# A change to a kernel

A Trainium2 kernel in raw Bass. Each change is traced through the code before it is run; then its result is given, and at the end why.

## The inputs

From the reference program:

~~~python
D_MODEL = 1024
BATCH = 1
SEQ = 1024
DEPTH = 1
DEC_BATCH = 1
DEC_SEQ = 32
PAST_LEN = 256
CHUNK = 64
Q_BLOCK = 128
SB_HEADS = 8
SB_HEAD_DIM = 64
SB_WIDTH = SB_HEADS * SB_HEAD_DIM
MLA_HEADS = 8
MLA_NOPE_DIM = 64
MLA_ROPE_DIM = 32
MLA_V_DIM = 64
MLA_Q_LORA = 384
MLA_KV_LORA = 256
MLA_WIDTH = MLA_HEADS * MLA_V_DIM
ROPE_THETA = 10000.0
PEER_HEADS = 8
PEER_N_KEYS = 128
PEER_N_EXPERTS = PEER_N_KEYS * PEER_N_KEYS
PEER_TOPK = 16
PEER_KEY_DIM = 256
PEER_HALF = PEER_KEY_DIM // 2
PEER_BLOCK = 128
ALPHA = (2.0 * DEPTH) ** 0.25
BETA = (8.0 * DEPTH) ** -0.25
EPS = 1e-5
NEG_INF = -1e30
IN_SIZES = (SB_WIDTH, SB_WIDTH, SB_WIDTH, MLA_Q_LORA, MLA_KV_LORA, MLA_ROPE_DIM, D_MODEL, D_MODEL)
IN_SPLITS = tuple(int(s) for s in np.cumsum(IN_SIZES)[:-1])
IN_WIDTH = int(sum(IN_SIZES))
kernel_name = "hybrid_stickbreak_mla_peer_stream_step"
~~~

The reference program's inputs, by name, type and shape:

~~~text
x_prompt: float32 [1, 1024, 1024]
x_sample: float32 [1, 32, 1024]
cache_sb_k: float32 [1, 1, 256, 8, 64]
cache_sb_v: float32 [1, 1, 256, 8, 64]
cache_mla_ckv: float32 [1, 1, 256, 256]
cache_mla_kpe: float32 [1, 1, 256, 32]
w_in: float32 [1, 1024, 4256]
q_norm_g: float32 [1, 384]
w_uq: float32 [1, 384, 768]
kv_norm_g: float32 [1, 256]
w_uk: float32 [1, 256, 512]
w_uv: float32 [1, 256, 512]
w_oa: float32 [1, 512, 1024]
w_ob: float32 [1, 512, 1024]
w_out: float32 [1, 1024, 1024]
ln1_g: float32 [1, 1024]
ln1_b: float32 [1, 1024]
peer_wq: float32 [1, 1024, 2048]
peer_sub_keys: float32 [1, 8, 2, 128, 128]
peer_u: float32 [1, 16384, 1024]
peer_v: float32 [1, 16384, 1024]
ln2_g: float32 [1, 1024]
ln2_b: float32 [1, 1024]
~~~

## The kernel

This version passes the check below. Parts that the changes do not touch are left out, as marked.

~~~python
from contextlib import ExitStack
import concourse.bass as bass
from concourse import mybir
F32 = mybir.dt.float32
BF16 = mybir.dt.bfloat16
U32 = mybir.dt.uint32
ALU = mybir.AluOpType
ACT = mybir.ActivationFunctionType
AX = mybir.AxisListType.X
P = 128
D = 1024
KC = D // P
# ... lines 13 to 16 left out
HEADS, HD = 8, 64
SBW = HEADS * HD
QL, KVL, RD = 384, 256, 32
QC, VC = QL // P, KVL // P
MD = HD + RD
CHUNK = 64
PKEYS, TOPK, EXPERTS = 128, 16, 128 * 128
# ... lines 24 to 34 left out
FG = 108512
# ... lines 36 to 42 left out
    def at(self, name, offset, shape, dtype=F32):
        return self.nc.alloc_sbuf_tensor_at(name, shape, dtype, offset=self.BASE + offset)
class Group:
    def __init__(self, n, tiles):
# ... lines 47 to 49 left out
        self.at, self.width = {}, 0
        for t in tiles:
            self.at[t] = self.width
            self.width += rows_of(t)
        self.old = P * self.prompt[0]
        self.past = self.old + self.width
# ... lines 56 to 62 left out
def sems(nc, stack, *names, ids=None):
    return [stack.enter_context(nc.semaphore(n, num=None if ids is None else next(ids))) for n in names]
def banks(nc, stack, name, n):
    return [stack.enter_context(nc.psum_tensor(f"{name}{i}", [P, 512], F32)) for i in range(n)]
def hybrid_stream_step(nc, a):
# ... lines 68 to 71 left out
    a["peer_scores"] = nc.dram_tensor("peer_scores", ((TILES + 1) * HEADS, P, 2 * PKEYS), F32).ap()
    a["dense_hT"] = nc.dram_tensor("dense_hT", (P, KC, P * DENSE), F32).ap()
# ... lines 74 to 79 left out
    m["far"] = mem.at("far_mask", 2048, [P, P])
    m["eps"] = mem.at("epsilon", 2560, [P, 1])
    m["iota_u"] = mem.at("rank_iota_u", 2624, [P, TOPK], U32)
    m["iota"] = mem.at("rank_iota", 2688, [P, TOPK])
    m["token_u"] = mem.at("dense_token_u", 2752, [P, DENSE], U32)
    m["token"] = mem.at("dense_token", 2784, [P, DENSE])
    m["zero"] = mem.at("zeros", 4064, [P, 1024])
    m["dense_hT_in"] = mem.at("dense_hT", FG + 38912, [P, KC, P * DENSE])
    m["key_columns"] = [mem.at(f"key_columns{i}", FG + 51200 + 4096 * i, [P, KC, P]) for i in range(5)]
# ... lines 89 to 96 stand in the diff
        m["gate_stored"] = sems(nc, s, *[f"gate_stored{i}" for i in range(4)])
        m["h_stored"] = sems(nc, s, "h_stored_a", "h_stored_b")
        m["scores_stored"] = sems(nc, s, *[f"scores_stored{i}" for i in range(SCORE_STAGES)])
        m["keys_in"] = sems(nc, s, *[f"key_columns_in{i}" for i in range(5)])
        bg = Experts(nc, mem, s, a, m)
        spaces = [foreground(mem, g) for g in groups]
        for g in groups:
            f = spaces[g.n]
            project(nc, mem, a, m, f, g, bg, groups[:g.n])
            stick_attend(nc, mem, a, m, f, g, bg, groups[:g.n + 1])
            mla_project(nc, mem, a, m, f, g, bg)
            mla_attend(nc, mem, a, m, f, g, bg)
            merge(nc, mem, a, m, f, g, bg)
# ... lines 110 to 112 left out
def foreground(mem, g):
    n, W, at = g.n, g.width, mem.at
# ... lines 115 to 124 left out
    f["mv"] = at(f"mla_v{n}", FG + 32768, [P, g.key_tiles, SBW])
    f["mqT"] = at(f"mla_qT{n}", FG + 49152, [P, HEADS, W])
    f["obT"] = at(f"mla_outT{n}", FG + 92032, [P, 4, W])
    f["mergedT"] = at(f"mergedT{n}", FG + 24576, [P, KC, W])
    f["w_out"] = at(f"w_out{n}", FG + 36864, [P, KC, D])
    f["ln1_g"] = at(f"ln1_g{n}", FG + 69632, [P, D])
    f["ln1_b"] = at(f"ln1_b{n}", FG + 73728, [P, D])
    f["hT"] = at(f"hT{n}", FG + 86016, [P, KC, W])
    f["xT"] = at(f"xT{n}", FG + 38912, [P, KC, W])
# ... lines 134 to 141 stand in the diff
    NORM_AFTER = 10
    IDS = 192
    SLOTS, FLATS = 22, 8
# ... lines 145 to 154 stand in the diff
        self.nc, self.a, self.m = nc, a, m
        self.ring = mem.at("expert_rows", 4064, [P, self.RING, 2 * D])
        self.h = [mem.at(f"h_tile{i}", 77792 + 4096 * i, [P, D]) for i in range(2)]
        self.acc = [mem.at(f"ff_sum{i}", 85984 + 4096 * i, [P, D]) for i in range(2)]
        self.sc = [mem.at(f"expert_scores{i}", 94176 + 1024 * i, [P, 2, PKEYS]) for i in range(2)]
        at = lambda name, offset, shape, dtype=F32: mem.at(name, 96224 + offset, shape, dtype)
        self.best = at("best", 0, [P, 2, TOPK])
        self.besti = at("best_index", 128, [P, 2, TOPK], U32)
        self.pos = at("pair_position", 384, [P, TOPK], U32)
# ... lines 164 to 168 left out
        self.left = at("scores_left", 1024, [P, 2, PKEYS])
# ... lines 170 to 187 left out
        (self.fine, self.soft, self.shared, self.indexed, self.dotted, self.gelud, self.weighed, self.used, self.sum_set,
         self.step, self.log_done, self.rstd_done, self.bias_done, self.scaled, self.gained, self.y_done) = sems(
            nc, stack, "route_step", "softmax_step", "gates_ready", "index_ready", "dotted", "gelu_done", "coef_done", "place_used", "ff_sum_set",
            "y_step", "y_log", "y_rstd", "y_bias", "y_scaled", "y_gained", "y_done")
        self.got = sems(nc, stack, *[f"place_in{i}" for i in range(self.RING)])
        self.sc_in = sems(nc, stack, "expert_scores_in0", "expert_scores_in1")
        self.h_in = sems(nc, stack, *[f"h_tile_in{i}" for i in range(len(GATHERED))])
        self.y_out = sems(nc, stack, *[f"y_out{i}" for i in range(len(GATHERED))])
        self.added = sems(nc, stack, *[f"gates_added{i}" for i in range(DENSE)])
        self.lay_out()
        self.blocks = 0
        self.table = None
    def lay_out(self):
# ... lines 201 to 216 left out
        for p, (kind, _) in enumerate(self.places):
            total[p % self.RING] += 16 if kind == "row" else 32
# ... lines 219 to 222 left out
        for p, (kind, x) in enumerate(self.places):
            step = x + self.LAG if kind == "row" else self.tile_last[x] + self.LAG + self.NORM_AFTER + 1
# ... lines 225 to 239 left out
        for block, rows, batch, heads, _ in self.SHARES:
# ... lines 241 to 288 left out
    def clear_last(self, pool):
        if self.blocks >= 2:
            pool.sem_clear(self.stage_ids(self.blocks))
    def begin(self, g, stage):
        self.ids = iter(self.stage_ids(self.blocks))
        self.blocks += 1
        self.block = (g, stage)
        self.events = self.beside.get(self.block, [])
        self.at, self.last_part = {"DVE": 0, "ACT": 0}, 0
        self.table = None
    def upto(self, engine, part):
        start, end = self.at[engine], int(len(self.events) * part + 1e-6)
        self.at[engine] = max(start, end)
# ... lines 302 to 309 left out
    def act(self, part):
        for e in self.upto("ACT", self.last_part if part < 1 else 1):
            if e[0] == "rows":
                self.act_rows(self.nc.scalar, range(e[1], e[1] + e[2]))
            elif e[2] == self.SOFTMAX_AFTER:
                self.act_softmax(self.nc.scalar, e[1])
            elif e[2] == self.INDEX_AFTER:
# ... lines 317 to 354 left out
    def fetch(self, pool, p):
        kind, x = self.places[p]
        to = self.ring[:, p % self.RING, :]
        if kind == "gains":
            pool.dma_start(to[:, 0:D], self.a["ln2_g"].partition_broadcast(P)).then_inc(self.got[p % self.RING], 16)
            pool.dma_start(to[:, D:2 * D], self.a["ln2_b"].partition_broadcast(P)).then_inc(self.got[p % self.RING], 16)
# ... lines 361 to 367 left out
        pool.indirect_dma_start(to, None, self.a["experts"], bass.IndirectOffsetOnAxis(ap=index[:, k:k + 1], axis=0)
# ... lines 369 to 390 left out
    def act_softmax(self, act, r):
# ... lines 392 to 394 left out
        elif t != SAMPLE:
# ... lines 396 to 436 left out
    def act_rows(self, act, steps):
# ... lines 438 to 441 left out
        rows = [x for x in steps if x < self.n_rows]
# ... lines 443 to 445 left out
        elif rows:
# ... lines 447 to 540 left out
        before = self.count[r, n] - self.STAGE_OPS[n]
# ... lines 542 to 554 left out
    def stage(self, v, r, n):
# ... lines 556 to 589 left out
        return [v.scalar_tensor_tensor(self.expert[:], self.pick[:, 0, :], float(PKEYS), self.pick[:, 1, :], ALU.mult, ALU.add)]
    def unit_of(self, t, h):
        return self.units.index((GATHERED.index(t), t, h))
def wait_for_scores(engine, m, groups):
    units = HEADS * sum(len(tiles) for tiles in GROUPS[:groups])
    for i in range(SCORE_STAGES):
        if units:
            engine.wait_ge(m["scores_stored"][i], 16 * units // SCORE_STAGES)
def project(nc, mem, a, m, f, g, bg, earlier):
    bg.begin(g.n, "project")
    with ExitStack() as s:
        W = g.width
        xT, w = f["xT"], f["w_in"]
# ... lines 603 to 607 left out
        blocks = [(0, SBW, "q"), (SBW, SBW, "k"), (2 * SBW, SBW, "v"), (c0, QL, "c"),
                  (c0 + QL, KVL + RD, "ckr"), *[(c0 + QL + KVL + RD + 512 * i, 512, "g") for i in range(4)]]
        plan = []
        for b, (_, width, kind) in enumerate(blocks):
            if kind == "v":
                plan += [(b, "v", 0, t) for t in g.tiles]
                continue
            for j in range(width // P):
                plan.append((b, kind[0], P * j, {"c": j + QC * (kind == "ckr")}.get(kind[0], j)))
            if kind == "ckr":
                plan.append((b, "r", KVL, 0))
        N = len(plan)
        on_act = [e[1] != "r" for e in plan]
        freed_by = [sum(1 for k in range(n + 1) if on_act[k] == on_act[n]) for n in range(N)]
        gates_of = [n for n, e in enumerate(plan) if e[1] == "g"]
        acts = lambda b: sum(1 for n in range(last_of[b] + 1) if on_act[n])
        fixed_in, old_in, filled, copied, turned_by, rope_half, kpe_done, made, zeroed = sems(
            nc, s, "fixed_in", "old_keys_in", "p_filled", "p_copied", "p_turned", "p_rope_half", "kpe_done", "const_made", "zeros_set", ids=bg.ids)
        w_in = sems(nc, s, "w_in_a", "w_in_b", ids=bg.ids)
        first_w_in = sems(nc, s, "first_w_in", "rest_of_first_w_in", ids=bg.ids)
        x_in, = sems(nc, s, "x_in", ids=bg.ids)
# ... lines 629 to 634 stand in the diff
            n_old = 0
            wait_for_scores(sp, m, g.n)
            for b, (col, width, kind) in enumerate(blocks):
                if b >= 2:
                    sp.wait_ge(filled, last_of[b - 2] + 1)
                if b == 0 and g.n > 0:
                    continue
                if b == 0:
                    for x in range(width // P):
                        sp.dma_start(w[0][:, :, P * x:P * (x + 1)], w_rows[:, :, P * x:P * (x + 1)]).then_inc(first_w_in[x > 0], 16)
                        if x == 0:
# ... lines 646 to 659 stand in the diff
                        n_old += 2
                    if g.old:
                        sp.dma_start(f["kT"][:, :, 0:g.old], a["out_kT"].rearrange("(k p) t -> p k t", p=P)[:, :, 0:g.old]).then_inc(old_in, 16)
                        sp.dma_start(f["v"][:, 0:g.prompt[0], :], a["out_v"][0:g.old, :].rearrange("(k p) c -> p k c", p=P)).then_inc(old_in, 16)
                        n_old += 2
            sp.wait_ge(copied, acts(1))
            for to, at, n in g.runs:
                sp.dma_start(a["out_kT"].rearrange("(k p) t -> p k t", p=P)[:, :, at:at + n], f["kT"][:, :, g.old + to:g.old + to + n]).then_inc(m["out_stored"], 16)
            sp.wait_ge(copied, acts(2))
# ... lines 669 to 673 left out
            for to, at, n in g.runs:
                sp.dma_start(a["out_kpeT"][:, at:at + n], f["kpeT"][HD:MD, to:to + n]).then_inc(m["out_stored"], 16)
# ... lines 676 to 699 left out
                pool.tensor_copy(m["iota"][:], m["iota_u"][:]).then_inc(made, 1)
                pool.tensor_copy(m["token"][:], m["token_u"][:]).then_inc(made, 1)
                pool.wait_ge(made, 14)
                pool.wait_ge(zeroed, 1)
            bg.pool()
        @block.tensor
        def _(pe):
            seen = 0
            for n, (b, kind, col, j) in enumerate(plan):
# ... lines 709 to 715 stand in the diff
                elif n == 0:
                    pe.wait_ge(first_w_in[0], 16)
                    pe.wait_ge(x_in, 16 * len(g.runs))
                elif n == 1 and g.n == 0:
                    pe.wait_ge(first_w_in[1], 16 * (SBW // P - 1))
                if n >= NB:
                    k = n - NB
                    pe.wait_ge(copied if on_act[k] else turned_by, freed_by[k])
                out = ps[n % NB]
                for k in range(KC):
                    if kind == "v":
                        r = rows_of(j)
                        mm = nc.tensor.matmul(out[0:r, :], xT[:, k, g.at[j]:g.at[j] + r], w[b % 2][:, k, :],
                                              start=(k == 0), stop=(k == KC - 1))
                    elif kind == "r":
                        mm = nc.tensor.matmul(out[HD:HD + 2 * RD, 0:W], w[b % 2][:, k, col:col + 2 * RD], xT[:, k, :],
                                              start=(k == 0), stop=(k == KC - 1))
                    else:
                        mm = nc.tensor.matmul(out[:, 0:W], w[b % 2][:, k, col:col + P], xT[:, k, :],
                                              start=(k == 0), stop=(k == KC - 1))
                mm.then_inc(filled, 1)
        @block.vector
        def _(dve):
            for n, (b, kind, col, j) in enumerate(plan):
                if kind == "r":
                    dve.wait_ge(fixed_in, 32 * len(g.runs))
                    dve.wait_ge(filled, n + 1)
                    nc.vector.tensor_tensor(turned[HD:MD, :], ps[n % NB][HD:MD, 0:W], f["cos"][HD:MD, :], ALU.mult).then_inc(rope_half, 1)
                    nc.vector.tensor_tensor(f["kpeT"][HD:MD, :], ps[n % NB][MD:MD + RD, 0:W], f["sin"][HD:MD, :], ALU.mult).then_inc(turned_by, 1)
                    dve.wait_ge(rope_half, 1)
                    dve.wait_ge(turned_by, 1)
                    nc.vector.tensor_tensor(f["kpeT"][HD:MD, :], f["kpeT"][HD:MD, :], turned[HD:MD, :], ALU.add).then_inc(kpe_done, 1)
                bg.dve((n + 1) / N)
# ... lines 749 to 755 stand in the diff
                act.wait_ge(filled, e + 1)
                src = ps[e % NB]
                if kind == "q":
                    nc.scalar.mul(f["qT"][:, j, :], src[:, 0:W], float(HD) ** -0.5).then_inc(copied, 1)
                elif kind == "k":
                    nc.scalar.copy(f["kT"][:, j, g.old:g.old + W], src[:, 0:W]).then_inc(copied, 1)
                elif kind == "v":
                    r = rows_of(j)
                    nc.scalar.copy(f["v"][0:r, g.slot(j), :], src[0:r, :]).then_inc(copied, 1)
                elif kind == "c":
                    nc.scalar.copy(f["craw"][:, j, :], src[:, 0:W]).then_inc(copied, 1)
                else:
# ... lines 768 to 772 left out
                    for to, at, wide in g.runs:
                        act.dma_start(a["gatesT"][row:row + P, at:at + wide], gate[n % 4][:, to:to + wide]).then_inc(gate_out[n % 4], 16)
# ... lines 775 to 782 left out
def stick_attend(nc, mem, a, m, f, g, bg, upto):
    bg.begin(g.n, "stick")
    with ExitStack() as s:
# ... lines 786 to 800 left out
        Z = 6
        zb = banks(nc, s, f"log_weight_ps{g.n}_", Z)
        ob = banks(nc, s, f"stick_out_ps{g.n}_", 2)
        z_done, abs_done, exp_done, ln_done, sp_done, sp_masked, rest_done, zeroed, s_done, w_done, av_done, o_copied = sems(
            nc, s, "z_done", "abs_done", "exp_neg_abs_done", "ln_done", "sp_done", "sp_masked", "rest_done", "rest_zeroed",
            "log_weight_done", "weight_done", "av_done", "stick_o_copied", ids=bg.ids)
# ... lines 807 to 809 left out
        def scores(u):
            for x in range(4):
                for n in (2 * u, 2 * u + 1):
                    i, nq, key, rows, vt, diag, par, last = items[n]
                    at, half = g.at[i], slice(HD * par, HD * par + HD)
                    mm = nc.tensor.matmul(zb[n % Z][0:rows, nq * x:nq * (x + 1)], f["kT"][half, x, key:key + rows],
                                          f["qT"][half, x, at:at + nq], start=(x == 0), stop=(x == 3), skip_group_check=True)
                    if x == 3:
                        mm.then_inc(z_done, 1)
# ... lines 819 to 833 left out
        def values(u):
            for x in range(4):
                for n in (2 * u, 2 * u + 1):
                    i, nq, key, rows, vt, diag, par, last = items[n]
                    h, half = 2 * x + par, slice(HD * par, HD * par + HD)
                    mm = nc.tensor.matmul(ob[par][half, nq * x:nq * (x + 1)], f["v"][0:rows, vt, HD * h:HD * (h + 1)],
                                          w[n % A][0:rows, nq * x:nq * (x + 1)], start=(diag and x == 0), stop=last,
                                          skip_group_check=True)
                    if x == 3:
                        mm.then_inc(av_done, 1)
# ... lines 844 to 853 left out
        def _(pe):
            for u in range(N // 2 + 3):
# ... lines 856 to 864 left out
                if u < N // 2:
                    if u >= 3:
                        pe.wait_ge(w_done, 2 * u - 4)
                    scores(u)
# ... lines 869 to 921 left out
                        nc.vector.tensor_tensor(v3, v3, m["before"][0:rows, 0:nq].unsqueeze(1).broadcast_to([rows, 4, nq]), ALU.mult).then_inc(sp_masked, 1)
# ... lines 923 to 935 left out
def mla_project(nc, mem, a, m, f, g, bg):
    bg.begin(g.n, "mla_project")
    with ExitStack() as s:
        W, i0 = g.width, 2 * g.n
        lat = f["craw"]
        w_uq = mem.at(f"w_uq{g.n}", FG + 61440, [P, QC, HEADS * MD])
        w_uqs = mem.at(f"w_uq_swapped{g.n}", FG + 70656, [P, QC, HEADS * RD])
# ... lines 943 to 953 left out
        w_in, g_in, old_in, sq_done, ss_done, root_done, inv_done, normed, filled, copied, roped, turned, kpe_in, out_done = sems(
            nc, s, "uw_in", "gain_in", "old_mla_in", "sq_done", "ss_done", "log_done", "inv_done", "normed",
            "m_filled", "m_copied", "m_roped", "m_turned", "m_kpe", "m_out", ids=bg.ids)
        chunks = (range(QC), range(QC, QC + VC))
        squares = [(k, nn) for k in range(2) for nn in chunks[k]]
        plan = []
        for h in range(HEADS):
            if h % 4 == 0:
                plan.append(("s", h // 4, 0, W))
            plan.append(("q", h, 0, W))
        plan += [("k", x, 0, W) for x in range(HEADS // 2)]
        if g.sample:
            plan += [("p", x, 0, PAST) for x in range(HEADS // 2)]
        plan += [("v", t, g.at[t], rows_of(t)) for t in g.tiles]
        if g.sample:
            plan += [("w", x, P * x, P) for x in range(2)]
        N = len(plan)
        kinds = "".join(e[0] for e in plan)
# ... lines 972 to 978 left out
        def _(sp):
            sp.dma_start(gain[:], a["norm_gains"]).then_inc(g_in, 16)
            sp.dma_start(w_uq[:], a["w_uq"].rearrange("(k p) c -> p k c", p=P)).then_inc(w_in, 16)
            sp.dma_start(w_uqs[:], a["w_uq_swapped"].rearrange("(k p) c -> p k c", p=P)).then_inc(w_in, 16)
            sp.dma_start(w_uk[:], a["w_uk"].rearrange("(k p) c -> p k c", p=P)).then_inc(w_in, 16)
            sp.dma_start(w_uv[:], a["w_uv"].rearrange("(k p) c -> p k c", p=P)).then_inc(w_in, 16)
# ... lines 985 to 987 left out
            if g.sample:
                sp.dma_start(past[:], a["past_ckvT"].rearrange("(k p) t -> p k t", p=P)).then_inc(w_in, 16)
# ... lines 990 to 996 left out
            for to, at, n in g.runs:
                sp.dma_start(a["out_ckvT"].rearrange("(k p) t -> p k t", p=P)[:, :, at:at + n], lat[:, QC:QC + VC, to:to + n]).then_inc(out_done, 16)
# ... lines 999 to 1012 left out
        def _(pe):
# ... lines 1014 to 1017 left out
            pe.wait_ge(w_in, 64 + 16 * g.sample)
            pe.wait_ge(normed, len(squares))
            for n, (kind, j, at, width) in enumerate(plan):
                if n >= NB:
                    k = n - NB
                    if kinds[k] == "s":
                        pe.wait_ge(turned, 8 * (plan[k][1] + 1))
# ... lines 1025 to 1029 left out
                if kind in "qs":
                    for k in range(QC):
                        if kind == "q":
                            mm = nc.tensor.matmul(out[0:MD, 0:W], w_uq[:, k, MD * j:MD * (j + 1)], lat[:, k, :],
                                                  start=(k == 0), stop=(k == QC - 1))
                        else:
                            mm = nc.tensor.matmul(out[:, 0:W], w_uqs[:, k, P * j:P * (j + 1)], lat[:, k, :],
                                                  start=(k == 0), stop=(k == QC - 1))
                else:
                    for k in range(VC):
                        latent = past[:, k, at:at + width] if kind in "pw" else lat[:, QC + k, at:at + width]
                        if kind in "kp":
                            mm = nc.tensor.matmul(out[:, 0:width], w_uk[:, k, P * j:P * (j + 1)], latent,
                                                  start=(k == 0), stop=(k == VC - 1))
                        else:
                            mm = nc.tensor.matmul(out[0:width, :], latent, w_uv[:, k, :], start=(k == 0), stop=(k == VC - 1))
                mm.then_inc(filled, 1)
        @block.scalar
        def _(act):
# ... lines 1049 to 1059 left out
            for n, (kind, j, at, width) in enumerate(plan):
                if kind != "s":
                    act.wait_ge(filled, n + 1)
                    if kind == "q":
                        nc.scalar.copy(f["mqT"][0:HD, j, :], ps[n % NB][0:HD, 0:W]).then_inc(copied, 1)
                    elif kind in "kp":
                        key = g.old if kind == "k" else g.past
                        for x in range(2):
                            nc.scalar.copy(f["mkT"][0:HD, 2 * j + x, key:key + width], ps[n % NB][HD * x:HD * (x + 1), 0:width]).then_inc(copied, 1)
                    else:
                        slot = g.slot(j) if kind == "v" else g.key_tiles - 2 + j
                        nc.scalar.copy(f["mv"][0:width, slot, :], ps[n % NB][0:width, :]).then_inc(copied, 1)
                bg.act((n + 1) / N)
        @block.vector
        def _(dve):
# ... lines 1075 to 1080 left out
            for n, (kind, h, at, width) in enumerate(plan):
                if kind == "q":
                    dve.wait_ge(filled, n + 1)
                    if h:
                        dve.wait_ge(roped, h)
                    src, swp, quarter = ps[n % NB], ps[turns[h // 4] % NB], slice(RD * (h % 4), RD * (h % 4 + 1))
# ... lines 1087 to 1091 left out
def mla_attend(nc, mem, a, m, f, g, bg):
    bg.begin(g.n, "mla")
    with ExitStack() as s:
# ... lines 1095 to 1109 left out
        sp = [s.enter_context(nc.psum_tensor(f"score_ps{i0 + i}", [P, 1024], F32)) for i in range(2)]
        tp = s.enter_context(nc.psum_tensor(f"probsT_ps{g.n}", [P, 1024], F32))
        op = s.enter_context(nc.psum_tensor(f"mla_out_ps{g.n}", [P, 512], F32))
        oT = s.enter_context(nc.psum_tensor(f"mla_outT_ps{g.n}", [P, 512], F32))
        s_done, masked, max_done, nm_done, p_done, t_done, t_copied, av_done, inv_done, on_done, oT_done, oT_copied = sems(
            nc, s, "ms_done", "ms_masked", "max_done", "nm_done", "p_done", "t_done", "t_copied", "m_av_done",
            "m_inv", "on_done", "oT_done", "oT_copied", ids=bg.ids)
# ... lines 1117 to 1119 left out
        def _(sp):
# ... lines 1121 to 1123 left out
            for to, at, n in g.runs:
                sp.dma_start(f["gates"][0][:, :, to:to + n], a["gatesT"].rearrange("(g k p) t -> k p g t", g=2, p=P)[0][:, :, at:at + n]).then_inc(m["sig0_in"], 16)
# ... lines 1126 to 1134 left out
        def _(pe):
            for t in range(N + 3):
                if t < N:
# ... lines 1138 to 1142 left out
                    for c in range(0, nk, 512):
                        w = min(512, nk - c)
                        mm = nc.tensor.matmul(sp[t % 2][0:r, c:c + w], f["mqT"][0:MD, h, g.at[i]:g.at[i] + r],
                                              f["mkT"][0:MD, h, first + c:first + c + w], start=True, stop=True)
                    mm.then_inc(s_done, 1)
                n = t - 1
                if 0 <= n < N:
# ... lines 1150 to 1154 left out
                    for x, (off, rows, vt) in enumerate(keys_of(i)[2]):
                        mm = nc.tensor.transpose(tp[0:rows, P * x:P * x + r], p[n % 2][0:r, off:off + rows], m["ident"][0:r, 0:r])
                    mm.then_inc(t_done, 1)
                n = t - 2
                if 0 <= n < N:
# ... lines 1160 to 1165 left out
                    for x, (off, rows, vt) in enumerate(tiles):
                        mm = nc.tensor.matmul(op[0:r, HD * h:HD * (h + 1)], pT[n % 2][0:rows, P * x:P * x + r],
                                              f["mv"][0:rows, vt, HD * h:HD * (h + 1)], start=(x == 0), stop=(x == len(tiles) - 1),
                                              skip_group_check=True)
                    mm.then_inc(av_done, 1)
                n = t - 3
                if 0 <= n < N and items[n][1] == HEADS - 1:
# ... lines 1173 to 1177 left out
                    for x in range(4):
                        mm = nc.tensor.transpose(oT[:, P * x:P * x + r], on[turn(i) % 2][0:r, P * x:P * (x + 1)], m["ident"][0:r, 0:r])
                    mm.then_inc(oT_done, 1)
# ... lines 1181 to 1246 left out
def merge(nc, mem, a, m, f, g, bg):
    bg.begin(g.n, "merge")
    with ExitStack() as s:
        W = g.width
        WB = 5
# ... lines 1252 to 1255 left out
        next_in, filled, opened, gated, merged = sems(nc, s, "next_weights_in", "g_filled", "g_sigmoid", "g_gated", "g_merged", ids=bg.ids)
        sig_in = sems(nc, s, "sig_in_a", "sig_in_b", ids=bg.ids)
        wo_in = sems(nc, s, *[f"wo_in{i}" for i in range(WB)], ids=bg.ids)
        block = s.enter_context(nc.Block(no_gpsimd_drain=True))
        @block.sync
        def _(sp):
            def load_w_o(j):
                if j >= WB:
                    sp.wait_ge(filled, j - WB + 1)
# ... lines 1265 to 1267 left out
            for j in range(1, KC):
# ... lines 1269 to 1275 left out
                for to, at, n in g.runs:
                    sp.dma_start(sig[j % 2][:, :, to:to + n], a["gatesT"].rearrange("(g k p) t -> k p g t", g=2, p=P)[j][:, :, at:at + n]).then_inc(sig_in[j % 2], 16)
# ... lines 1278 to 1287 left out
        def _(pe):
            for j in range(KC):
# ... lines 1290 to 1295 left out
                for x, o in enumerate((f["oaT"], f["obT"])):
                    for k in range(4):
                        mm = nc.tensor.matmul(ps[2 * (j % 4) + x][:, 0:W], wo[j % WB][:, x, k, :], o[:, k, :], start=(k == 0), stop=(k == 3))
                mm.then_inc(filled, 1)
        @block.scalar
        def _(act):
            for j in range(KC):
                if j >= 3 and j % 2:
                    bg.act((j - 1) / KC)
                if j == 0:
                    act.wait_ge(m["sig0_in"], 16 * (runs_before + len(g.runs)))
# ... lines 1307 to 1312 left out
        def _(dve):
            for j in range(KC):
                dve.wait_ge(opened, j + 1)
                dve.wait_ge(filled, j + 1)
                if j >= 2:
                    dve.wait_ge(merged, j - 1)
                for x in range(2):
                    nc.vector.tensor_tensor(part[2 * (j % 2) + x][:], ps[2 * (j % 4) + x][:, 0:W], sig[j % 2][:, x, :],
                                            ALU.mult).then_inc(gated, 1)
                dve.wait_ge(gated, 2 * (j + 1))
                nc.vector.tensor_tensor(f["mergedT"][:, j, :], part[2 * (j % 2)][:], part[2 * (j % 2) + 1][:], ALU.add).then_inc(merged, 1)
                if j % 2:
# ... lines 1325 to 1330 stand in the diff
        w_out, gain, b = f["w_out"], f["ln1_g"], f["ln1_b"]
        i0 = 2 * g.n
        x = [mem.at(f"x_rows{i0 + i}", FG + 4096 * i, [P, D]) for i in range(2)]
        r_ = [mem.at(f"residual{i0 + i}", FG + 8192 + 4096 * i, [P, D]) for i in range(2)]
        hs = [mem.at(f"h_stage{i0 + i}", FG + 16384 + 4096 * i, [P, D]) for i in range(2)]
        st = [mem.at(f"stats{i0 + i}", FG + 99328 + 64 * i, [P, 16]) for i in range(2)]
        ps = banks(nc, s, f"out_ps{g.n}_", 4)
        tp = banks(nc, s, f"hT_ps{g.n}_", 4)
        filled, res_done, step, log_done, rstd_done, scaled, h_done, turned, t_copied = sems(
            nc, s, "n_filled", "n_res", "n_step", "n_log", "n_rstd", "n_scaled", "h_done", "h_turned", "hT_copied", ids=bg.ids)
        x_in = sems(nc, s, "xr_in_a", "xr_in_b", ids=bg.ids)
        h_out = m["h_stored"]
        T = len(g.tiles)
        dense = [t for t in g.tiles if t in DENSE_TILES]
        block = s.enter_context(nc.Block(no_gpsimd_drain=True))
        @block.sync
        def _(sp):
            for n, t in enumerate(g.tiles):
                r = rows_of(t)
                if n >= 2:
# ... lines 1351 to 1358 stand in the diff
                sp.dma_start(a["h_rows"][P * t:P * t + r, :], hs[n % 2][0:r, :]).then_inc(h_out[n % 2], 16)
                if t in dense:
                    d = P * DENSE_TILES.index(t)
                    sp.wait_ge(t_copied, 2 * (n + 1))
                    sp.dma_start(a["dense_hT"][:, :, d:d + P], f["hT"][:, :, g.at[t]:g.at[t] + P]).then_inc(m["hT_stored"], 16)
        @block.gpsimd
        def _(pool):
            bg.clear_last(pool)
            bg.pool()
        @block.tensor
        def _(pe):
            for n in range(T + 1):
                if n < T:
# ... lines 1372 to 1374 left out
                    for c in range(2):
                        for k in range(KC):
                            mm = nc.tensor.matmul(ps[2 * (n % 2) + c][0:r, :], f["mergedT"][:, k, at:at + r],
                                                  w_out[:, k, 512 * c:512 * (c + 1)], start=(k == 0), stop=(k == KC - 1))
                        mm.then_inc(filled, 1)
                n -= 1
                if n >= 0:
# ... lines 1382 to 1385 left out
                    for k in range(KC):
                        mm = nc.tensor.transpose(tp[2 * (n % 2) + k // 4][:, P * (k % 4):P * (k % 4) + r],
                                                 hs[n % 2][0:r, P * k:P * (k + 1)], m["ident"][0:r, 0:r])
                        if k % 4 == 3:
                            mm.then_inc(turned, 1)
        @block.scalar
        def _(act):
            for n in range(T + 1):
                if n < T:
# ... lines 1395 to 1401 left out
                if k >= 0:
                    t = g.tiles[k]
                    r, at = rows_of(t), g.at[t]
                    for y in range(2):
                        act.wait_ge(turned, 2 * k + y + 1)
                        src = tp[2 * (k % 2) + y][:].rearrange("p (x q) -> p x q", x=4)[:, :, 0:r]
                        nc.scalar.copy(f["hT"][:, 4 * y:4 * y + 4, at:at + r], src).then_inc(t_copied, 1)
                bg.act(min(1.0, (n + 1) / T))
        @block.vector
        def _(dve):
            for n, t in enumerate(g.tiles):
# ... lines 1413 to 1415 left out
                dve.wait_ge(x_in[n % 2], 16 * (n // 2 + 1))
                s_ = st[n % 2]
                for c in range(2):
                    cols = slice(512 * c, 512 * (c + 1))
                    dve.wait_ge(filled, 2 * n + c + 1)
# ... lines 1421 to 1427 left out
                bg.dve((n + 0.4) / T)
# ... lines 1429 to 1434 left out
                if n >= 2:
                    dve.wait_ge(turned, 2 * (n - 1))
                    dve.wait_ge(h_out[n % 2], 16 * (h_stores(g.n, n % 2) + n // 2))
                nc.vector.tensor_tensor(hs[n % 2][0:r, :], r_[n % 2][0:r, :], b[0:r, :], ALU.add).then_inc(h_done, 1)
                bg.dve((n + 1) / T)
def score_experts(nc, mem, a, m, f, g, bg, following):
    bg.begin(g.n, "scores")
    with ExitStack() as s:
# ... lines 1443 to 1456 stand in the diff
        block = s.enter_context(nc.Block(no_gpsimd_drain=True))
# ... lines 1458 to 1475 stand in the diff
                sp.dma_start(f2["w_in"][0][:], a["w_in"].rearrange("(k p) c -> p k c", p=P)[:, :, 0:SBW]).then_inc(m["w0_in"], 16)
            if not following:
# ... lines 1478 to 1485 stand in the diff
            bg.clear_last(pool)
            bg.pool()
        @block.tensor
# ... lines 1489 to 1514 stand in the diff
            for i in range(2):
                act.wait_ge(m["h_stored"][i], 16 * h_stores(g.n + 1, i))
            for h in range(HEADS + 1):
                if h < HEADS:
                    for c in range(2):
                        act.wait_ge(q_filled, 2 * h + c + 1)
                        if h >= 2:
                            act.wait_ge(scored, T * (h - 1))
                        src = qp[2 * (h % 2) + c]
# ... lines 1524 to 1528 left out
                if h >= 1:
                    for x in range(T):
                        n = T * (h - 1) + x
                        act.wait_ge(scored, n + 1)
                        if n >= SB:
                            act.wait_ge(sc_out[n % SB], 16 * (stored + n // SB))
                        nc.scalar.copy(stage[n % SB][:], scp[n % 4][:, 0:2 * PKEYS]).then_inc(kept, 1)
# ... lines 1536 to 1542 left out
def dense_experts(nc, mem, a, m, bg):
    bg.begin(len(GROUPS), "dense")
    with ExitStack() as s:
        W = P * DENSE
        LAG, AHEAD = 24, 2
        KB, VB, GB, AB = 5, 5, 4, LAG + 5
# ... lines 1549 to 1557 left out
        (filled, gelud, gated, v_filled, summed, res, step, log_done, rstd_done, bias_done, scaled, gained, y_done, y_out) = sems(
            nc, s, "dense_filled", "dense_gelu", "dense_weighed", "dense_out_filled", "sample_summed", "l_res", "l_step", "l_log",
            "l_rstd", "l_bias", "l_scaled", "l_gained", "l_done", "l_out", ids=bg.ids)
        vals_in = sems(nc, s, *[f"dense_values_in{i}" for i in range(VB)], ids=bg.ids)
        gts_in = sems(nc, s, *[f"dense_gates_in{i}" for i in range(GB)], ids=bg.ids)
        hd_in, s_in, ln_in = sems(nc, s, "dense_h_in", "sample_sums_in", "ln2_in", ids=bg.ids)
# ... lines 1564 to 1567 left out
        def _(sp):
            table = a["experts"].rearrange("(n p) c -> n p c", p=P)
            gates_of = a["gates_by_expert"].rearrange("(n p t) o -> n p (t o)", p=P, t=W)
            for it in range(ET + LAG):
                if 2 <= it < ET:
                    if it >= KB:
                        sp.wait_ge(filled, it - KB + 1)
# ... lines 1575 to 1587 left out
                if it == ET:
                    sp.wait_ge(filled, ET)
# ... lines 1590 to 1609 left out
        def _(pe):
            pe.wait_ge(m["hTd_in"], 16)
            for it in range(ET + LAG):
                if it < ET:
# ... lines 1614 to 1616 left out
                    for k in range(KC):
                        mm = nc.tensor.matmul(up[it % 2][:, 0:W], keys[it % KB][:, k, :], hTd[:, k, :], start=(k == 0), stop=(k == KC - 1))
                    mm.then_inc(filled, 1)
                e = it - LAG
                if e >= 0:
                    pe.wait_ge(gated, e + 1)
                    pe.wait_ge(vals_in[e % VB], 16 * (e // VB + 1))
                    for d in range(DENSE):
                        for half in range(2):
                            mm = nc.tensor.matmul(out[d][:, 512 * half:512 * (half + 1)], w[e % AB][:, P * d:P * (d + 1)],
                                                  vals[e % VB][:, 512 * half:512 * (half + 1)], start=(e == 0), stop=(e == ET - 1))
                    mm.then_inc(v_filled, 1)
# ... lines 1629 to 1640 left out
        def _(act):
            wait_for_scores(act, m, len(GROUPS))
            for it in range(ET + LAG):
                if it < ET:
                    act.wait_ge(filled, it + 1)
# ... lines 1646 to 1702 left out
def kernel(x_prompt, x_sample, cache_sb_k, cache_sb_v, cache_mla_ckv, cache_mla_kpe, w_in, q_norm_g, w_uq, kv_norm_g,
           w_uk, w_uv, w_oa, w_ob, w_out, ln1_g, ln1_b, peer_wq, peer_sub_keys, peer_u, peer_v, ln2_g, ln2_b):
# ... lines 1705 to 1707 left out
    half = RD // 2
    swap = np.concatenate([np.arange(half, RD), np.arange(half)])
    x = np.concatenate([np.asarray(x_prompt)[0], np.asarray(x_sample)[0]], axis=0)
    w_in0, w_uq0 = np.asarray(w_in)[0], np.asarray(w_uq)[0]
    c_kr = 3 * SBW + QL + KVL
    positions = np.concatenate([np.arange(SEQ), PAST + np.arange(NEW)]).astype(np.float32)
    rates = (np.float32(10000.0) ** (-np.arange(half, dtype=np.float32) / np.float32(half))).astype(np.float32)
    angles = rates[:, None] * positions[None, :]
    cos, sin = np.cos(angles), np.sin(angles)
    arrays = {
        "x": x,
        "xT": x.T,
        "w_in": w_in0,
        "w_kr_swapped": w_in0[:, c_kr:c_kr + RD][:, swap],
        "past_sb_kT": np.asarray(cache_sb_k)[0, 0].reshape(PAST, SBW).T,
        "past_sb_v": np.asarray(cache_sb_v)[0, 0].reshape(PAST, SBW),
        "past_ckvT": np.asarray(cache_mla_ckv)[0, 0].T,
        "past_kpeT": np.asarray(cache_mla_kpe)[0, 0].T,
        "cosT": np.concatenate([cos, cos], axis=0),
        "sinT": np.concatenate([-sin, sin], axis=0),
        "norm_gains": np.concatenate([np.asarray(q_norm_g)[0], np.asarray(kv_norm_g)[0]]).reshape(QC + VC, P).T,
        "w_uq": w_uq0,
        "w_uq_swapped": w_uq0.reshape(QL, HEADS, MD)[:, :, HD:][:, :, swap].reshape(QL, HEADS * RD),
# ... lines 1731 to 1737 left out
        "peer_wq": np.asarray(peer_wq)[0],
        "sub_keysT": np.asarray(peer_sub_keys)[0].transpose(0, 1, 3, 2).reshape(HEADS * 2 * PKEYS, PKEYS),
        "experts": np.concatenate([np.asarray(peer_u)[0], np.asarray(peer_v)[0]], axis=1),
        "key_columns": np.asarray(peer_u)[0].reshape(EXPERTS // P, P, KC, P).transpose(0, 3, 2, 1),
# ... lines 1742 to 1746 left out
    a = {k: nc.dram_tensor(f"in_{k}", v.shape, F32, kind="ExternalInput").ap() for k, v in arrays.items()}
# ... lines 1748 to 1750 left out
    outs = {"out_y": (TOKENS, D), "out_kT": (SBW, TOKENS), "out_v": (TOKENS, SBW), "out_ckvT": (KVL, TOKENS), "out_kpeT": (RD, TOKENS)}
    for k, shape in outs.items():
        a[k] = nc.dram_tensor(k, shape, F32, kind="ExternalOutput").ap()
# ... lines 1754 to 1756 left out
    k, ckv, kpe = (np.ascontiguousarray(r[n].T) for n in ("out_kT", "out_ckvT", "out_kpeT"))
# ... lines 1758 to 1760 left out
    new = [[state(k, w, HEADS, HD), state(v, w, HEADS, HD), state(ckv, w, KVL), state(kpe, w, RD)] for w in both]
    return (y[both[0]].reshape(1, SEQ, D), y[both[1]].reshape(1, NEW, D), *new[0], *new[1])
~~~

## The check

Each version is built for the chip and then run in the instruction-level simulator with its race detector on. The run must end, and the outputs must be finite and agree with the reference within bounds. A version can fail by a data race, a semaphore race, a deadlock, NaN or inf, wrong values, a read of memory that it has not written, or a refusal by the build. The simulator fills memory that was never written with NaN and refuses most reads of bytes that still belong to an earlier tile.

## Change 1, to the kernel above

~~~diff
--- before.py
+++ after.py
@@ -89,8 +89,9 @@
     groups = [Group(n, tiles) for n, tiles in enumerate(GROUPS)]
     with ExitStack() as s:
         m["zero_done"], = sems(nc, s, "dense_gates_zeroed")
-        m["x_in"], m["w0_in"], m["sig0_in"], m["wq0_in"] = sems(
-            nc, s, "next_xT_in", "next_w_in_in", "next_gates_in", "next_wq_in")
+        m["x_in"], m["w0_in"], m["sig0_in"], m["sub0_in"] = sems(
+            nc, s, "next_xT_in", "next_w_in_in", "next_gates_in", "next_sub_keys_in")
+        m["wq_in"] = sems(nc, s, "next_wq_in_a", "next_wq_in_b")
         m["wo0_in"] = sems(nc, s, "next_w_o_in_a", "next_w_o_in_b")
         m["hTd_in"], = sems(nc, s, "dense_hT_in")
         m["out_stored"], m["mla_stored"], m["hT_stored"] = sems(nc, s, "keys_and_values_stored", "mla_stored", "dense_hT_stored")
@@ -134,8 +135,10 @@
     f["w_in"] = [at(f"w_in_block{2 * n + i}", FG + 51200 + 16384 * i, [P, KC, 512]) for i in range(2)]
     f["w_o"] = [at(f"w_o{5 * n + i}", FG + x, [P, 2, 4, P]) for i, x in enumerate((99712, 104416 - FG, 0, 4096, 12288))]
     f["gates"] = [at(f"gates{2 * n + i}", FG + x, [P, 2, W]) for i, x in enumerate((82432, 8192))]
-    f["wq"] = [at(f"wq_head{3 * n + i}", FG + x, [P, KC, 2 * PKEYS]) for i, x in enumerate((77824, 0, 8192))]
-    f["sub"] = [at(f"sub_keysT{3 * n + i}", FG + x, [P, 2, PKEYS]) for i, x in enumerate((98304, 16384, 17408))]
+    halves = ((77824, 81920), (99712, 104416 - FG), (0, 4096), (8192, 12288))
+    f["wq"] = [[at(f"wq_half{8 * n + 2 * i + c}", FG + x, [P, KC // 2, 2 * PKEYS]) for c, x in enumerate(xs)] for i, xs in enumerate(halves)]
+    f["sub"] = at(f"sub_keysT_first{n}", FG + 98304, [P, 2, PKEYS])
+    f["subs"] = at(f"sub_keysT_all{n}", FG + 31744, [P, HEADS - 1, 2, PKEYS])
     return f
 class Experts:
     RING, LAG = 9, 4
@@ -145,10 +148,10 @@
     STAGE_OPS = (2, 4, 2, 3, 1, 2, 1, 1, 2, 1, 1, 1, 1)
     SOFTMAX_AFTER, INDEX_AFTER = 6, 12
     SHARES = (
-        ((1, "project"), 46, 1, 7, 10), ((1, "stick"), 18, 4, 5, 36), ((1, "mla_project"), 9, 1, 1, 14), ((1, "mla"), 12, 2, 4, 30),
-        ((1, "merge"), 11, 2, 1, 14), ((1, "norm"), 9, 1, 1, 12), ((1, "scores"), 24, 1, 5, 12),
-        ((2, "project"), 46, 1, 5, 26), ((2, "stick"), 26, 4, 5, 64), ((2, "mla_project"), 10, 1, 2, 30), ((2, "mla"), 22, 2, 4, 56),
-        ((2, "merge"), 11, 2, 2, 24), ((2, "norm"), 11, 1, 1, 20), ((2, "scores"), 23, 1, 5, 20),
+        ((1, "project"), 42, 1, 9, 10), ((1, "stick"), 18, 2, 5, 38), ((1, "mla_project"), 10, 1, 1, 16), ((1, "mla"), 16, 2, 4, 34),
+        ((1, "merge"), 7, 1, 1, 12), ((1, "norm"), 10, 1, 1, 14), ((1, "scores"), 26, 1, 3, 12),
+        ((2, "project"), 40, 1, 8, 40), ((2, "stick"), 26, 2, 5, 66), ((2, "mla_project"), 12, 1, 2, 30), ((2, "mla"), 25, 2, 4, 60),
+        ((2, "merge"), 7, 1, 1, 18), ((2, "norm"), 12, 1, 1, 22), ((2, "scores"), 27, 1, 3, 28),
         ((3, "dense"), 1000, 1, 24, 108),
     )
     def __init__(self, nc, mem, stack, a, m):
@@ -629,6 +632,13 @@
         gate_out, gates_before = m["gate_stored"], 16 * 4 * sum(len(x.runs) for x in earlier)
         last_of = {b: max(n for n, e in enumerate(plan) if e[0] == b) for b in range(len(blocks))}
         block = s.enter_context(nc.Block(no_gpsimd_drain=True))
+        def load(engine, b, half):
+            col, width, kind = blocks[b]
+            to = w[b % 2][:, 4 * half:4 * half + 4, :]
+            engine.dma_start(to[:, :, 0:width], a["w_in"].rearrange("(k p) c -> p k c", p=P)[:, 4 * half:4 * half + 4, col:col + width]).then_inc(w_in[b % 2], 16)
+            if kind == "ckr":
+                engine.dma_start(to[:, :, width:width + RD],
+                                 a["w_kr_swapped"].rearrange("(k p) c -> p k c", p=P)[:, 4 * half:4 * half + 4, :]).then_inc(w_in[b % 2], 16)
         @block.sync
         def _(sp):
             w_rows = a["w_in"].rearrange("(k p) c -> p k c", p=P)
@@ -646,14 +656,12 @@
                             for to, at, n in g.runs:
                                 sp.dma_start(xT[:, :, to:to + n], a["xT"].rearrange("(k p) t -> p k t", p=P)[:, :, at:at + n]).then_inc(x_in, 16)
                     continue
-                sp.dma_start(w[b % 2][:, :, 0:width], w_rows[:, :, col:col + width]).then_inc(w_in[b % 2], 16)
-                if kind == "ckr":
-                    sp.dma_start(w[b % 2][:, :, width:width + RD],
-                                 a["w_kr_swapped"].rearrange("(k p) c -> p k c", p=P)).then_inc(w_in[b % 2], 16)
+                load(sp, b, 0)
                 if b == 2:
                     for to, at, n in g.runs:
                         sp.dma_start(f["cos"][HD:MD, to:to + n], a["cosT"][:, at:at + n]).then_inc(fixed_in, 16)
                         sp.dma_start(f["sin"][HD:MD, to:to + n], a["sinT"][:, at:at + n]).then_inc(fixed_in, 16)
+                if b == 6:
                     if g.sample:
                         sp.dma_start(f["kT"][:, :, g.past:g.keys], a["past_sb_kT"].rearrange("(k p) t -> p k t", p=P)).then_inc(old_in, 16)
                         sp.dma_start(f["v"][:, g.key_tiles - 2:g.key_tiles, :], a["past_sb_v"].rearrange("(k p) c -> p k c", p=P)).then_inc(old_in, 16)
@@ -709,7 +717,7 @@
                 if b != seen:
                     seen = b
                     loads = sum(2 if k == "ckr" else 1 for x, (_, _, k) in enumerate(blocks) if 1 <= x <= b and x % 2 == b % 2)
-                    pe.wait_ge(w_in[b % 2], 16 * loads)
+                    pe.wait_ge(w_in[b % 2], 32 * loads)
                 if n == 0 and g.n > 0:
                     pe.wait_ge(m["w0_in"], 16 * g.n)
                     pe.wait_ge(m["x_in"], 16 * g.n)
@@ -749,7 +757,11 @@
         @block.scalar
         def _(act):
             n = done = 0
+            load(act, 1, 1)
             for e, (b, kind, col, j) in enumerate(plan):
+                if e and b != plan[e - 1][0] and b + 1 < len(blocks):
+                    act.wait_ge(filled, e)
+                    load(act, b + 1, 1)
                 if kind == "r":
                     bg.act((e + 1) / N)
                     continue
@@ -1325,6 +1337,10 @@
                     bg.dve((j + 1) / KC)
 def h_stores(groups, i):
     return sum((len(tiles) + 1 - i) // 2 for tiles in GROUPS[:groups])
+def load_queries(engine, a, halves, h, arrived):
+    rows = a["peer_wq"].rearrange("(k p) (h c) -> h p k c", p=P, h=HEADS)[h]
+    for c in range(2):
+        engine.dma_start(halves[c][:], rows[:, 4 * c:4 * c + 4, :]).then_inc(arrived, 16)
 def first_norm(nc, mem, a, m, f, g, bg):
     bg.begin(g.n, "norm")
     with ExitStack() as s:
@@ -1351,8 +1367,9 @@
                     sp.wait_ge(res_done, 2 * (n - 1))
                 sp.dma_start(x[n % 2][0:r, :], a["x"][P * t:P * t + r, :]).then_inc(x_in[n % 2], 16)
                 if n == 1:
-                    sp.dma_start(f["wq"][0][:], a["peer_wq"].rearrange("(k p) (h c) -> h p k c", p=P, h=HEADS)[0]).then_inc(m["wq0_in"], 16)
-                    sp.dma_start(f["sub"][0][:], a["sub_keysT"].rearrange("(h c p) n -> h p c n", h=HEADS, c=2)[0]).then_inc(m["wq0_in"], 16)
+                    for h in range(2):
+                        load_queries(sp, a, f["wq"][h], h, m["wq_in"][h])
+                    sp.dma_start(f["sub"][:], a["sub_keysT"].rearrange("(h c p) n -> h p c n", h=HEADS, c=2)[0]).then_inc(m["sub0_in"], 16)
             for n, t in enumerate(g.tiles):
                 r = rows_of(t)
                 sp.wait_ge(h_done, n + 1)
@@ -1443,14 +1460,15 @@
         W, T = g.width, len(g.tiles)
         i0 = 2 * g.n
         wide = P * T
-        wq, sub = f["wq"], f["sub"]
+        wq = f["wq"]
         qT = [mem.at(f"peer_qT{i0 + i}", FG + 18432 + 3072 * i, [P, 2, wide]) for i in range(2)]
         SB = SCORE_STAGES
         stage = [mem.at(f"score_stage{SB * g.n + i}", FG + 24576 + 1024 * i, [P, 2 * PKEYS]) for i in range(SB)]
         qp = banks(nc, s, f"peer_q_ps{g.n}_", 4)
         scp = banks(nc, s, f"peer_score_ps{g.n}_", 4)
         q_filled, q_copied, scored, kept = sems(nc, s, "q_filled", "q_copied", "scored", "scores_kept", ids=bg.ids)
-        wq_in = sems(nc, s, "wq_in_a", "wq_in_b", "wq_in_c", ids=bg.ids)
+        wq_in = sems(nc, s, "wq_in_a", "wq_in_b", "wq_in_c", "wq_in_d", ids=bg.ids)
+        sub_in, = sems(nc, s, "sub_keys_in", ids=bg.ids)
         sc_out, stored = m["scores_stored"], HEADS * sum(len(tiles) for tiles in GROUPS[:g.n]) // SB
         per = 3 if g.sample else 2
         copies = 2 + 2 * g.sample
@@ -1458,18 +1476,11 @@
         units = HEADS * T
         @block.sync
         def _(sp):
-            wq_of = a["peer_wq"].rearrange("(k p) (h c) -> h p k c", p=P, h=HEADS)
-            sub_of = a["sub_keysT"].rearrange("(h c p) n -> h p c n", h=HEADS, c=2)
-            def load(h):
-                if h >= 3:
-                    sp.wait_ge(q_filled, 2 * (h - 2))
-                    sp.wait_ge(scored, T * (h - 2))
-                sp.dma_start(wq[h % 3][:], wq_of[h]).then_inc(wq_in[h % 3], 16)
-                sp.dma_start(sub[h % 3][:], sub_of[h]).then_inc(wq_in[h % 3], 16)
             for i in range(2):
                 sp.wait_ge(m["h_stored"][i], 16 * h_stores(g.n + 1, i))
-            load(1)
-            load(2)
+            load_queries(sp, a, wq[2], 2, wq_in[2])
+            sp.dma_start(f["subs"][:], a["sub_keysT"].rearrange("(h c p) n -> p h c n", h=HEADS, c=2)[:, 1:HEADS]).then_inc(sub_in, 16)
+            load_queries(sp, a, wq[3], 3, wq_in[3])
             for g2, f2 in following:
                 for to, at, n in g2.runs:
                     sp.dma_start(f2["xT"][:, :, to:to + n], a["xT"].rearrange("(k p) t -> p k t", p=P)[:, :, at:at + n]).then_inc(m["x_in"], 16)
@@ -1478,8 +1489,9 @@
                 sp.dma_start(m["dense_hT_in"][:], a["dense_hT"]).then_inc(m["hTd_in"], 16)
                 for e in range(2):
                     sp.dma_start(m["key_columns"][e][:], a["key_columns"][e]).then_inc(m["keys_in"][e], 16)
-            for h in range(3, HEADS):
-                load(h)
+            for h in range(4, HEADS):
+                sp.wait_ge(q_filled, 2 * (h - 3))
+                load_queries(sp, a, wq[h % 4], h, wq_in[h % 4])
             sp.wait_ge(m["hT_stored"], 16 * sum(t in DENSE_TILES for tiles in GROUPS[:g.n + 1] for t in tiles))
         @block.gpsimd
         def _(pool):
@@ -1489,26 +1501,30 @@
         def _(pe):
             for h in range(HEADS + 1):
                 if h < HEADS:
-                    if h == 0:
-                        pe.wait_ge(m["wq0_in"], 32 * (g.n + 1))
+                    if h < 2:
+                        pe.wait_ge(m["wq_in"][h], 32 * (g.n + 1))
                     else:
-                        pe.wait_ge(wq_in[h % 3], 32 * (h // 3 + (h % 3 > 0)))
+                        pe.wait_ge(wq_in[h % 4], 32 * (h // 4 + (h % 4 >= 2)))
                     for c in range(2):
                         if h >= 2:
                             pe.wait_ge(q_copied, copies * (h - 2) + copies * (c + 1) // 2)
                         for k in range(KC):
-                            mm = nc.tensor.matmul(qp[2 * (h % 2) + c][:, 0:W], wq[h % 3][:, k, PKEYS * c:PKEYS * (c + 1)], f["hT"][:, k, :],
+                            mm = nc.tensor.matmul(qp[2 * (h % 2) + c][:, 0:W], wq[h % 4][k // 4][:, k % 4, PKEYS * c:PKEYS * (c + 1)], f["hT"][:, k, :],
                                                   start=(k == 0), stop=(k == KC - 1))
                         mm.then_inc(q_filled, 1)
                 if h >= 1:
                     pe.wait_ge(q_copied, copies * h)
+                    if h == 1:
+                        pe.wait_ge(m["sub0_in"], 16 * (g.n + 1))
+                    elif h == 2:
+                        pe.wait_ge(sub_in, 16)
                     for x, t in enumerate(g.tiles):
                         n = T * (h - 1) + x
                         if n >= 4:
                             pe.wait_ge(kept, n - 3)
                         for c in range(2):
                             mm = nc.tensor.matmul(scp[n % 4][:, PKEYS * c:PKEYS * (c + 1)], qT[(h - 1) % 2][:, c, P * x:P * (x + 1)],
-                                                  sub[(h - 1) % 3][:, c, :], start=True, stop=True)
+                                                  f["sub"][:, c, :] if h == 1 else f["subs"][:, h - 2, c, :], start=True, stop=True)
                         mm.then_inc(scored, 1)
         @block.scalar
         def _(act):
~~~

### Trace

1. The hunks, in order.
- Top level: `wq0_in` becomes `sub0_in`; a pair `m["wq_in"]` is added.
- `foreground`: query weights become four pairs of half buffers; `sub` holds head 0; `subs` holds heads 1 to 7 at FG+31744.
- `SHARES`: new numbers.
- `project`: `load` splits each block of `w_in` after the first, half from SP and half from ACT; old keys move from b == 2 to b == 6; the PE wait becomes `32 * loads`.
- `load_queries` is new; norm prefetches heads 0 and 1 plus `sub`.
- `score_experts`: four query slots, new semaphores, counts and operands.

2. Do the new query buffers collide? A half is [P, 4, 256] fp32, 4096 bytes. Relative to FG, slot 0 is 77824..86016. Slot 1 is 99712..103808 plus absolute 104416..108512, which ends exactly at FG. Slots 2 and 3 are 0..16384.
- Norm loads slots 0 and 1 while its own buffers live: x 0..8192, residual 8192..16384, hs 16384..24576, mergedT 24576 up, w_out 36864..69632, ln1 69632..77824, hT 86016 up, stats 99328..99456. `xT` occupies 38912 up to `w_in` at 51200, which fits W = 384, so hT ends at 98304 and `sub` takes 98304..99328. Nothing meets.
- The two pieces of slot 1 are the places of `w_o` 0 and 1, which merge reads beside the same expert work. Merge is over by then, so those bytes are free.

3. In scores, slots 2 and 3 cover norm's x and residual. SP first waits on `h_stored`, whose stores follow `h_done`, and that follows the residual reads. qT is 18432..24576. `subs` is 7*2*128*4 = 7168 bytes, 31744..38912, ending where the next `xT` begins. Its bytes were mergedT and the head of w_out, read by norm's matmuls, and `h_done` for each tile lies behind those. Stages begin at 24576 with 1024 bytes each, so up to seven fit below `subs`. The value of SCORE_STAGES is left out; a value of eight would collide, and no printed line shows that.

4. Are the query semaphores counted right? Each `load_queries` adds 32.
- h = 0 and 1: `m["wq_in"][h]` at 32*(g.n+1): 32, 64, 96 over three groups, one load per group.
- h = 2, 3: local slots 2, 3: 32*(0+1) = 32.
- h = 4, 5: slots 0, 1: 32*(1+0) = 32, their first local load.
- h = 6, 7: 32*(1+1) = 64.

Each is the full total issued so far, which the Trainium skill's DMA page demands, since partial values show nothing about which bytes landed. The second load on slot 2 (h = 6) is issued after `q_filled` 6, so head 2's wait has passed. No wait can be met by a later load.

5. Is a slot overwritten while read? h = 4 waits `q_filled` 2, which is head 0's two groups; h = 5 waits 4; h = 7 waits 8. The increment sits on the last matmul, and TensorE completes matmuls in order. The PE never needs h = 4 before head 0 is done, so there is no cycle either.

6. Sub keys: PE waits `sub0_in` 16*(g.n+1) at h == 1, one DMA per group, then `sub_in` 16 at h == 2. Operand `subs[:, h - 2]` at h = 2 is head 1, and at h = 8 index 6, head 7. The source slice `1:HEADS` gives those seven. Since `subs` is written once per group, the removed `scored` wait guarded nothing that remains. Query operand `wq[h % 4][k // 4][:, k % 4, ...]`: k = 5 is half 1, row 1, and half 1 holds rows 4..7. Correct.

7. In `project`, does every half arrive? SP issues half 0 for b = 1..8. ACT issues b = 1 before its loop, then, at the first entry of block b, b+1 up to 8. The test stands before the `kind == "r"` skip, and r is never first in its block. For b = 0 in group 0 the whole block is still loaded by SP; in later groups it comes from the prefetch.

8. Does ACT overwrite live weights? At the first entry e of block 1 it waits `filled` e, all of block 0, then writes w[0] for block 2. At block 7 it waits for block 6 and loads block 8 into w[0]. This matches SP's `last_of[b - 2] + 1`. The first ACT load has no wait: w[1] half 1 is FG+75776..83968, overlapping query slot 0 of the preceding scores. ACT itself waited for the final `scored` there, and PE completes in order, so all query matmuls were finished. It closes without relying on SP's `wait_for_scores`.

9. Counts on `w_in`: an ordinary block gives 16 + 16, ckr four DMAs, 64. For b = 4 the sum counts b = 2 (1) and b = 4 (2): 96, and the DMAs give 32 + 64 = 96. For b = 8: 5 loads, 160. A later load on the same semaphore needs the earlier block filled, so a wait cannot be met by mixed loads although two queues increment it.

10. Could ACT and PE lock? ACT at entry e has copied all entries before e, except r, freed by DVE. PE can therefore fill up to e - 1. The half for block b is issued on entry to b - 1, once PE has filled the blocks before b - 1, so PE may wait for it, but ACT's issue never waits for block b itself. The background work between does not depend on those weights in any printed line.

11. Old keys at b == 6 still precede the final waits after the loop; `n_old` is counted in the same place. Their columns, `0:g.old` and `g.past:`, are disjoint from ACT's writes. The line waiting on `old_in` is left out, as are 669 to 673.

12. `SHARES` sums: rows for group 1 are 42+18+10+16+7+10+26 = 129, as before; group 2, 149, as before. Heads are 24 and 24 in both. In group 1, heads accumulate 9, 14, 15, 19, 20, 21, 24, never behind the former 7, 12, 13, 17, 18, 19, 24, so routes are ready no later. More heads early could press on the 22 slots, but `lay_out` is left out, and no printed line shows a breach. The fifth number is also consumed there.

13. Semaphores grow by two global and two per scores stage (7 to 9), which is fewer than project's 14. Names in `load` (`blocks`, `w`, `w_in`) are all defined before use. DMA from ACT is HWDGE, plain fp32 copy, legal.

14. Weighing: buffers, counts and reuse close on printed lines. The riskiest new access is ACT's unguarded first load over query slot 0, closed by ACT's own `act.wait_ge(scored, n + 1)`. Remaining doubt lies in SCORE_STAGES and `lay_out`. The forecast is that it passes.

Verdict before the run: it passes the check (chance of passing: 80 in 100).

### Result

The version passed the check. It also gave the right result on a Trainium2 chip.

## Why change 1 passed

A near version read memory that it had not written, or went out of bounds:

~~~text
RuntimeError: Attempt to read data for sbuf tensor sub_keysT1_194 (id: 151) accessed memory that's potentially conflicting with
  - sub_keysT_all0_201 (line 44, 
~~~

From that version to this one:

~~~diff
--- before.py
+++ after.py
@@ -138,5 +138,5 @@
     halves = ((77824, 81920), (99712, 104416 - FG), (0, 4096), (8192, 12288))
     f["wq"] = [[at(f"wq_half{8 * n + 2 * i + c}", FG + x, [P, KC // 2, 2 * PKEYS]) for c, x in enumerate(xs)] for i, xs in enumerate(halves)]
-    f["sub"] = [at(f"sub_keysT{HEADS * n + h}", FG + (30720 + 1024 * h if h else 98304), [P, 2, PKEYS]) for h in range(HEADS)]
+    f["sub"] = at(f"sub_keysT_first{n}", FG + 98304, [P, 2, PKEYS])
     f["subs"] = at(f"sub_keysT_all{n}", FG + 31744, [P, HEADS - 1, 2, PKEYS])
     return f
@@ -1370,5 +1370,5 @@
                     for h in range(2):
                         load_queries(sp, a, f["wq"][h], h, m["wq_in"][h])
-                    sp.dma_start(f["sub"][0][:], a["sub_keysT"].rearrange("(h c p) n -> h p c n", h=HEADS, c=2)[0]).then_inc(m["sub0_in"], 16)
+                    sp.dma_start(f["sub"][:], a["sub_keysT"].rearrange("(h c p) n -> h p c n", h=HEADS, c=2)[0]).then_inc(m["sub0_in"], 16)
             for n, t in enumerate(g.tiles):
                 r = rows_of(t)
@@ -1461,5 +1461,5 @@
         i0 = 2 * g.n
         wide = P * T
-        wq, sub = f["wq"], f["sub"]
+        wq = f["wq"]
         qT = [mem.at(f"peer_qT{i0 + i}", FG + 18432 + 3072 * i, [P, 2, wide]) for i in range(2)]
         SB = SCORE_STAGES
@@ -1525,5 +1525,5 @@
                         for c in range(2):
                             mm = nc.tensor.matmul(scp[n % 4][:, PKEYS * c:PKEYS * (c + 1)], qT[(h - 1) % 2][:, c, P * x:P * (x + 1)],
-                                                  sub[h - 1][:, c, :], start=True, stop=True)
+                                                  f["sub"][:, c, :] if h == 1 else f["subs"][:, h - 2, c, :], start=True, stop=True)
                         mm.then_inc(scored, 1)
         @block.scalar
~~~

The place most easily broken is which tensor name the score matmuls read the sub keys through. Heads 1 to 7 arrive in one DMA into `f["subs"]`, 7168 bytes from FG+31744. The line that keeps this right is `f["sub"][:, c, :] if h == 1 else f["subs"][:, h - 2, c, :]`: head 0 comes from the tensor that norm filled, the others from the tensor that `sub_in` covers.

The near version declared per-head tiles at `FG + (30720 + 1024 * h if h else 98304)` and read `sub[h - 1]`. Its `sub_keysT1` lies at FG+31744, the first 1024 bytes of `sub_keysT_all0`. The printed DMA into those bytes goes through the second name, and the message refuses the read through the first as conflicting with it. The rule comes from the check's text and the message: most reads of bytes that still belong to another tile are refused, and this one was.

The addresses coincide for every head, since 31744 + 1024 * (h - 1) = 30720 + 1024 * h. The near version would therefore likely have read the right values on a chip (not run).

The rest holds through the recounted totals: 32 per query load, 96 on `w_in` at block 4, and reuse behind `sp.wait_ge(q_filled, 2 * (h - 3))`.

The trace in hindsight. No step that the forecast rests on proved false. The last sentence of step 12 has no printed support: the one printed loop over `SHARES`, `for block, rows, batch, heads, _ in self.SHARES:`, drops the fifth number. Step 6 decided the case: it tied `sub0_in` to `sub`, `sub_in` to `subs`, and ran the index from 0 at h = 2 to 6 at h = 8. It did not mention that a second name over the same bytes would be refused; step 14 ranked ACT's first load as the riskiest access instead.

Steps 3, 11 and 12 leaned on left-out lines: SCORE_STAGES, the wait on `old_in`, and `lay_out`. The pass settles those for this check: the stages likely number at most seven, and the new `SHARES` rows break no slot limit there. The correct chip result agrees, though it does not by itself prove every ordering.

To carry over. When several small buffers loaded one by one become one large buffer at a fixed address, check that every read uses the tensor name the DMA wrote, even where a second name would give identical bytes.
